# A change to a kernel

A Trainium2 kernel in Tile. Each change is traced through the code before it is run; then its result is given, and at the end why.

## The inputs

From the reference program:

~~~python
D_MODEL = 1024
BATCH = 1
SEQ = 1024
DEPTH = 1
HEAD_DIM = 64
ROPE_THETA = 10000.0
EPS = 1e-6
ATTN_SCALE = HEAD_DIM ** -0.5
Q_BLOCK = 128
DSA_HEADS = 8
DSA_Q_RANK = 256
DSA_KV_RANK = 128
IDX_HEADS = 8
IDX_DIM = 64
IDX_SCALE = IDX_HEADS ** -0.5 * IDX_DIM ** -0.5
DSA_TOPK_MAX = 256
NSA_HEADS = 8
NSA_KV_HEADS = 2
NSA_GROUP = NSA_HEADS // NSA_KV_HEADS
CMP_BLOCK = 32
CMP_STRIDE = 16
SLC_BLOCK = 64
SLC_COUNT = 16
WINDOW = 512
FORCE_BONUS = 1e4
MIX_WIDTH = DSA_HEADS * HEAD_DIM + NSA_HEADS * HEAD_DIM
IN_SIZES = (DSA_Q_RANK, DSA_KV_RANK, IDX_DIM, IDX_HEADS,
            NSA_HEADS * HEAD_DIM, 3 * 2 * NSA_KV_HEADS * HEAD_DIM, NSA_HEADS * 3)
IN_WIDTH = sum(IN_SIZES)
MEM_LEN = 256
XATTN_HEADS = 4
XATTN_HEAD_DIM = 128
D_FF = 4 * D_MODEL
kernel_name = "hybrid_dsa_nsa_memory_block"
~~~

The reference program's inputs, by name, type and shape:

~~~text
x: float32 [1, 1024, 1024]
mem: float32 [1, 256, 1024]
norm1_g: float32 [1, 1024]
w_in: float32 [1, 1024, 1760]
dsa_cq_g: float32 [1, 256]
dsa_ckv_g: float32 [1, 128]
w_dsa_uq: float32 [1, 256, 512]
w_dsa_ukv: float32 [1, 128, 128]
w_idx_q: float32 [1, 256, 512]
idx_k_ln_g: float32 [1, 64]
idx_k_ln_b: float32 [1, 64]
dsa_qn_g: float32 [1, 64]
dsa_kn_g: float32 [1, 64]
nsa_cmp_pe: float32 [1, 2, 32, 64]
w_nsa_cmp: float32 [1, 2, 32, 64, 64]
nsa_qn_g: float32 [1, 64]
nsa_kn_g: float32 [1, 3, 64]
w_out: float32 [1, 1024, 1024]
norm2_g: float32 [1, 1024]
mem_norm_g: float32 [1, 1024]
w_xq: float32 [1, 1024, 512]
w_xk: float32 [1, 1024, 512]
w_xv: float32 [1, 1024, 512]
xq_norm_g: float32 [1, 128]
xk_norm_g: float32 [1, 128]
w_xo: float32 [1, 512, 1024]
norm3_g: float32 [1, 1024]
w_ff_in: float32 [1, 1024, 4096]
w_ff_out: float32 [1, 4096, 1024]
~~~

## The kernel

This version passes the check below. Parts that the changes do not touch are left out, as marked.

~~~python
import math
from contextlib import ExitStack
import numpy as np
import concourse.bass as bass
import concourse.tile as tile
from concourse import mybir
F32 = mybir.dt.float32
F32R = mybir.dt.float32r
BF16 = mybir.dt.bfloat16
U32 = mybir.dt.uint32
I32 = mybir.dt.int32
I16 = mybir.dt.int16
U16 = mybir.dt.uint16
AF = mybir.ActivationFunctionType
ALU = mybir.AluOpType
AX = mybir.AxisListType
PSUM = bass.MemoryType.PSUM
DRAM = bass.MemoryType.DRAM
P = 128
L = 1024
DM = 1024
NT = L // P
PARTS = ((0, 4), (4, 4))
EPS = 1e-6
BIG = 1e30
TOPK = 256
IDX_SCALE = 8 ** -0.5 * 64 ** -0.5
XSCALE = 128 ** -0.5
NCMP = 63
KG = 2
NS = 4
G = 2
RINGS = {
    "p1": {"x4": 5, "st": 2, "relu": 4, "wraw": 4, "whi": 6, "wlo": 6, "c8": 4, "c4": 2, "kraw": 5, "pc": 2},
    "p2": {"x4": 5, "st": 1, "relu": 2, "whi": 4, "wlo": 4, "c8": 3, "c4": 1, "kraw": 4, "pc": 2},
    "dn": {"b4": 4, "h": 8, "relu": 2, "wraw": 2, "whi": 4, "wlo": 4},
    "res": {"b4": 4, "g": 2},
    "d2": {"b4": 2, "h": 8, "relu": 2, "whi": 4, "wlo": 4},
    "d3": {"h": 16, "relu": 2, "wraw": 4, "whi": 10, "wlo": 10},
}
PSUMS = {"p1": {"D": 4, "M": 3, "C": 1}, "main": {"S": 2, "PT": 2, "PV": 1, "D": 2, "M": 1}}
TAGS = {"p1": ("D", "M", "C"), "p2": ("D", "M", "D"), "dn": ("D", "M"), "d2": ("S", "PT"), "d3": ("D", "M")}
PLAN_HEAD = ("ag", "av")
PLAN_MAIN = ("ag",)
PLAN_TAIL = ("ag", "av")
SLC, WIN, DSA, IDX = 0, 2, 4, 5
_INS = ["x", "mem", "norm1_g", "w_in", "dsa_cq_g", "dsa_ckv_g", "w_dsa_uq", "w_dsa_ukv", "w_idx_q", "idx_k_ln_g",
# ... lines 48 to 73 left out
TC_ARGS = {"schedule_with_timeline_sim": True}
PACES = (1.35, 1.35, 1.35, 1.75, 1.75)
REST = 70.0
def drain(gen):
    for _ in gen:
        pass
# ... lines 80 to 93 left out
def merge(a, b):
    drain(beside(*a, *b))
def together(att, fill, projected):
    da = df = lead = 0.0
    tile_, need, part, pace = -1, -2, 0, PACES[0]
# ... lines 99 to 120 left out
def chain(*gens):
    for x in gens:
        yield from x
def alternate(*streams):
    streams = list(streams)
    i = 0
    while streams:
        i %= len(streams)
        w = next(streams[i], None)
        if w is None:
            streams.pop(i)
        else:
            i += 1
            yield w
def take(gen, amount):
    done = 0.0
    while done < amount:
        w = next(gen, None)
        if w is None:
            return
        done += w
        yield w
def build(nc, tc, I, C, out):
    v, s, g, te = nc.vector, nc.scalar, nc.gpsimd, nc.tensor
    ctx = ExitStack()
    W = {n: I[n][0] for n in I}
    cst = ctx.enter_context(tc.tile_pool(name="cst", bufs=1))
    dr = ctx.enter_context(tc.tile_pool(name="dr", bufs=1, space=DRAM))
    psum = {"pool": None, "n": None}
    at_pool = tc.tile_pool(name="at", bufs=1, side="right", reuse_waits="tile")
    at = at_pool.__enter__()
    sp_pool = tc.tile_pool(name="sp", bufs=1, side="right", reuse_waits="tile")
    srow = sp_pool.__enter__()
    p1_pool, p1_psum = tc.tile_pool(name="p1", bufs=1, reuse_waits="tile"), tc.tile_pool(name="ps1", bufs=1, space=PSUM)
    p1 = p1_pool.__enter__()
    psum.update(pool=p1_psum.__enter__(), n=PSUMS["p1"])
    def pst(tag, shape):
        return psum["pool"].tile(shape, F32, tag=tag, name="ps" + tag, bufs=psum["n"][tag],
                                 padded_shape=[P, 512 // int(np.prod(shape[2:]))] + list(shape[2:]))
    def ring(pool, tag, shape, dt=F32):
        n = RINGS[pool.name if isinstance(pool.name, str) else "dn"][tag]
        return pool.tile(shape, dt, tag=tag, name=tag, bufs=n)
    def row(ap):
        return ap[None, :]
    def const(name, shape, pool=cst):
        t = pool.tile(shape, F32, tag=name, name=name)
        nc.sync.dma_start(t, C[name])
        return t
    def const16(name, shape):
        t = at.tile(shape, BF16, tag=name, name=name)
        f = ring(p1, "x4", shape)
        nc.sync.dma_start(f, C[name])
        v.tensor_copy(t, f)
        return t
    def bcast(name, src, w):
        t = cst.tile([P, w], F32, tag=name, name=name)
        nc.sync.dma_start(t, src.to_broadcast([P, w]))
        return t
    def swap(x):
        return halves(x)[..., ::-1, :]
    def halves(x):
        if len(x.shape) == 2:
            return x.rearrange("p (j i) -> p j i", j=2)
        return x.rearrange("p h (j i) -> p h j i", j=2)
    def mm(o, a, b, start, stop):
        te.matmul(o, a, b, start=start, stop=stop)
    def small(pool, tag, w, dt=F32, bufs=2, p=P):
        return pool.tile([p, w], dt, tag=tag, name=tag, bufs=bufs)
    late = {"x": ring(p1, "x4", [P, DM])}
    nc.sync.dma_start(late["x"], I["x"][0, 0:P, :])
    ident = const("c_ident", [P, P])
    mhalf = cst.tile([P, 1], F32, tag="mhalf", name="mhalf")
    v.memset(mhalf, -0.5)
    def rsqrt_of(pool, ss, n, w, tag):
        ms = small(pool, tag + "ms", w)
        v.tensor_scalar(ms, ss, 1.0 / n, EPS, op0=ALU.mult, op1=ALU.add)
        r = small(pool, tag + "r", w)
        g.tensor_tensor(r, ms, mhalf[:, 0:1].to_broadcast([P, w]), op=ALU.pow)
        return r
    def split_ps(src, hi, lo):
        s.activation(hi, src, AF.Copy)
        v.tensor_tensor(lo, src, hi, op=ALU.subtract)
    plan = {"i": 0, "w": PLAN_MAIN}
    def split_w(raw, hi, lo):
        h, l = plan["w"][plan["i"] % len(plan["w"])]
        plan["i"] += 1
        if h == "a":
            s.activation(hi, raw, AF.Copy)
        elif h == "v":
            v.tensor_copy(hi, raw)
        else:
            g.tensor_scalar(hi, raw, 1.0, 1.0, op0=ALU.mult, op1=ALU.mult)
        (v if l == "v" else g).tensor_tensor(lo, raw, hi, op=ALU.subtract)
    def load_w(pool, shape, *srcs):
        raw = ring(pool, "wraw", shape)
        for dst, src in srcs:
            nc.sync.dma_start(dst(raw), src)
        hi, lo = ring(pool, "whi", shape, F32R), ring(pool, "wlo", shape, F32R)
        split_w(raw, hi, lo)
        return hi, lo
    wholes = {"i": 0}
    def load_whole(pool, shape, *srcs):
        wholes["i"] += 1
        raw = ring(pool, ("whi", "wlo")[wholes["i"] % 2], shape)
        for dst, src in srcs:
            nc.sync.dma_start(dst(raw), src)
        return [raw]
    turns = {"i": 0}
    def to_T(pool, x_t, xs, nk, turn=False):
        for c in range(0, nk, 4):
            m = min(4, nk - c)
# ... lines 232 to 241 left out
    def norm_T(pool, x_t, gb, xs):
        ss = small(at, "nss", 1)
        xn = ring(pool, "x4", [P, DM])
        s.activation(xn, x_t, AF.Square, accum_out=ss)
        r = rsqrt_of(at, ss, DM, 1, "n")
        v.scalar_tensor_tensor(xn, x_t, r[:, 0:1], gb, op0=ALU.mult, op1=ALU.mult)
        to_T(pool, xn, xs, DM // P)
    def norm_T2(pool, x_t, gb, xs):
        ss = small(pool, "nss", 1)
        s.activation(xs[0], x_t.rearrange("p (k c) -> p k c", c=P), AF.Square, accum_out=ss)
        r = rsqrt_of(pool, ss, DM, 1, "n")
        for c in range(0, DM, 512):
            xn = ring(pool, "relu", [P, 512])
            v.scalar_tensor_tensor(xn, x_t[:, c:c + 512], r[:, 0:1], gb[c // 512], op0=ALU.mult, op1=ALU.mult)
            to_T(pool, xn, [x[:, c // P:c // P + 4] for x in xs], 4)
    def weights(pool, xs, nk, wsrc, parts):
        w = sum(n for _, n in parts)
        for k0 in range(0, nk, KG):
            kn = min(KG, nk - k0)
            srcs, o = [], 0
            for c0, n in parts:
                srcs.append((lambda r, o=o, n=n: r[:, :, o:o + n],
                             wsrc[k0 * P:(k0 + kn) * P, c0:c0 + n].rearrange("(k p) n -> p k n", p=P)))
                o += n
            ws = load_w(pool, [P, kn, w], *srcs) if len(xs) == 2 else load_whole(pool, [P, kn, w], *srcs)
            for k in range(kn):
                yield [x[:, k, :] for x in ws]
    def gemm(pool, xs, nk, nt, wsrc, chunks, consume, begun=None):
        for ci, parts in enumerate(chunks):
            w = sum(n for _, n in parts)
# ... lines 272 to 285 left out
    def xT(pool, nt, whole=False):
        parts = [pool.tile([P, DM // P, nt * P], F32 if whole else F32R, tag="x" + n, name="x" + n)
                 for n in ("h" if whole else "hl")]
        return (parts, [lambda t, k, x=x: x[:, k, t * P:(t + 1) * P] for x in parts],
                lambda t: [x[:, :, t * P:(t + 1) * P] for x in parts])
    def gain(pool, src, tag="x4"):
        gb = ring(pool, tag, [P, DM])
        nc.sync.dma_start(gb, row(src).to_broadcast([P, DM]))
        return gb
    def gain2(pool, src):
        gs = [ring(pool, "h", [P, 512]) for _ in range(2)]
        for i, gb in enumerate(gs):
            nc.sync.dma_start(gb, row(src[i * 512:(i + 1) * 512]).to_broadcast([P, 512]))
        return gs
    qraw = [[[dr.tile([P, n, 256], F32, tag=f"q{k}{t}{c}", name=f"q{k}{t}{c}") for c in range(2)] for t, n in PARTS]
            for k in range(3)]
    oT_dr = [[dr.tile([P, P], F32, tag=f"o{t}{c}", name=f"o{t}{c}") for c in range(8)] for t in range(NT)]
    KX = [[dr.tile([P, 2, 256], F32R, tag=f"KX{a}{c}", name=f"KX{a}{c}") for c in range(2)] for a in range(2)]
    VX = [[dr.tile([P, 2, 256], F32R, tag=f"VX{a}{c}", name=f"VX{a}{c}") for c in range(2)] for a in range(2)]
    x2_dr = [dr.tile([P, DM], F32, tag=f"x2{t}", name=f"x2{t}") for t in range(NT)]
    ahead = {0: late["x"]}
    def load_x(x_t, t):
        return nc.sync.dma_start(x_t, I["x"][0, t * P:(t + 1) * P, :])
    def norm_ahead(pool):
        gb = gain(pool, W["norm1_g"])
        for t in range(4, 8):
            ss = small(at, "nss", 1)
            s.activation(ring(pool, "x4", [P, DM]), ahead[t], AF.Square, accum_out=ss)
            r = rsqrt_of(at, ss, DM, 1, "n")
            v.scalar_tensor_tensor(ahead[t], ahead[t], r[:, 0:1], gb, op0=ALU.mult, op1=ALU.mult)
            yield 1.0
    def project(pool, part, late, st):
# ... lines 318 to 340 left out
        KT = []
# ... lines 342 to 355 left out
        def stage_q(k, c, t, pt):
            if t == 0:
                qst[:] = [ring(pool, "st", [P, nt, 256])]
            if k != 1 and t % 2 == part:
                v.tensor_copy(qst[0][:, t, :], pt)
            else:
                s.activation(qst[0][:, t, :], pt, AF.Copy)
            if t == nt - 1:
                nc.sync.dma_start(qraw[k][part][c], qst[0])
        def consume(ci, t, pt):
            T = t0 + t
# ... lines 367 to 398 left out
            if ci in (5, 6):
                b = ci - 5
                V = st["V"][b]
                s.activation(kraw[t][:, 2 * b:2 * b + 2, :], pt[:, :128].rearrange("p (a d) -> p a d", d=64), AF.Copy)
                split_ps(pt[:, 128:256].rearrange("p (a d) -> p a d", d=64), V[:, T, :, 0, :], V[:, T, :, 1, :])
        def w_in(chunks, first, begun=None):
            return gemm(pool, xf, DM // P, nt, W["w_in"], chunks,
                        lambda ci, t, pt: consume(ci + first, t, pt), begun)
        def consume_kv(ci, t, pt):
            s.activation(kraw[t][:, DSA, :], pt[:, :64], AF.Copy)
            split_ps(pt[:, 64:128], st["Vd"][:, t0 + t, 0, :], st["Vd"][:, t0 + t, 1, :])
        def k_prep():
            for t in range(nt):
                T = t0 + t
                kr = kraw[t]
                ta = ring(pool, "relu", [P, 6, 64])
                s.activation(ta, kr, AF.Square)
                ss = small(pool, "kss", 6)
                v.tensor_reduce(ss, ta, axis=AX.X, op=ALU.add)
                r = rsqrt_of(pool, ss, 64, 6, "k")
                v.tensor_tensor(kr, kr, r[:, :, None].to_broadcast([P, 6, 64]), op=ALU.mult)
                g.tensor_tensor(kr, kr, kg[:, 0:6, :], op=ALU.mult)
                g.tensor_tensor(kr[:, IDX, :], kr[:, IDX, :], lnb, op=ALU.add)
                tb = ring(pool, "relu", [P, 6, 64])
                g.tensor_tensor(halves(ta), halves(kr), cos[:, T, None, None, :].to_broadcast([P, 6, 2, 32]), op=ALU.mult)
                v.tensor_tensor(halves(tb), swap(kr), halves(sin[:, T, :])[:, None, :, :].to_broadcast([P, 6, 2, 32]),
                                op=ALU.mult)
                kd = ring(pool, "x4", [P, 6, 2, 64])
                v.tensor_tensor(kd, ta[:, :, None, :].to_broadcast([P, 6, 2, 64]),
                                tb[:, :, None, :].to_broadcast([P, 6, 2, 64]), op=ALU.add)
                for h0, hn in ((0, 4), (4, 2)):
                    p2 = pst("M", [P, hn, P])
                    for h in range(hn):
                        te.transpose(p2[:, h, :], kd[:, h0 + h, :, :].rearrange("p b d -> p (b d)"), ident)
                    dst = st["K"][:, h0:h0 + hn, T * P:(T + 1) * P]
                    s.activation(dst, p2, AF.Copy)
                    v.tensor_tensor(dst[64:128], p2[64:128], dst[64:128], op=ALU.subtract)
                for u in range(4 if part + t == 0 else 0):
                    ahead[4 + u] = small(srow, "S", L, bufs=NS)
                    tc.keep_in_program_order(load_x(ahead[4 + u], 4 + u))
                yield 1.0
        KT += [ring(pool, "c8", [P, 2, nt * P + (0 if part else 16)]) for _ in range(2)]
        for kv in range(0 if part else 2):
            p3 = pe[:, kv, :].rearrange("p (a l) -> p a l", a=2)
            g.tensor_copy(KT[kv][0:64, :, nt * P:], p3[0:64])
            g.tensor_copy(KT[kv][64:128, :, nt * P:nt * P + 15], p3[64:128, :, 1:])
        yield from w_in([[(968, 256)]], 4, begun)
        yield from w_in([[(0, 256)], [(256, 200), (1736, 24)]], 0)
        pair_ = (w_in([[(1224, 256)], [(1480, 256)]], 5), compress(pool, part, KT, pe, st, ctab))
        yield from (alternate if part == 0 else chain)(*pair_)
        yield from gemm(pool, [lambda t, k, c=c: c[:, t, :] for c in ckv], 1, nt,
                        W["w_dsa_ukv"], [[(0, 128)]], consume_kv)
        yield from alternate(w_in([[(456, 256)], [(712, 256)]], 2), k_prep())
        ups = chain(*[gemm(pool, [lambda t, k, c=c: c[:, t, k, :] for c in cq], 2, nt,
                           W[name], [[(0, 256)], [(256, 256)]],
                           lambda ci, t, pt, k=k: stage_q(k, ci, t, pt)) for k, name in ((0, "w_dsa_uq"), (2, "w_idx_q"))])
        yield from ups if whole else alternate(ups, norm_ahead(pool))
    def compress(pool, part, KT, pe, st, ctab):
        t0, nt = PARTS[part]
        m0, nm = t0 * 8, nt * 8
        wc = W["w_nsa_cmp"].rearrange("k l d e -> k d l e")
        for kv in range(2):
            n = nm + (1 if part == 0 else 0)
            cp = pst(TAGS[pool.name][2], [P, 2, n])
            raw = ring(pool, "x4", [P, 8, 2, 64])
            for j in range(2):
# ... lines 465 to 469 left out
            cb = st["cb"][kv]
            if part == 0:
                b1 = small(pool, "cb1", 1, p=64)
                s.activation(b1, cp[64:128, 1, nm:n], AF.Copy)
                v.tensor_tensor(cb, cp[0:64, 0, nm:n], b1, op=ALU.add)
            cT = st["cT"][kv]
            s.activation(cT[:, :, m0:m0 + nm], cp[0:64, :, 0:nm], AF.Identity, bias=cb[:, 0:1])
            c1 = ring(pool, "relu", [P, 2, nm])[0:64]
            s.activation(c1, cp[64:128, :, 0:nm], AF.Copy)
            skip = 1 if part == 0 else 0
            dst = cT[:, :, m0 + skip - 1:m0 + nm - 1]
            v.tensor_tensor(dst, dst, c1[:, :, skip:], op=ALU.add)
            p2 = pst("M", [P, P])
            if kv == 0:
                te.transpose(p2[:, 0:64], cT.rearrange("p a n -> p (a n)"), ident[0:64, 0:64])
                ta = ring(pool, "relu", [P, 6, 64])
                ss = small(pool, "kcss", 1)
                s.activation(ta[:, 0, :], p2[:, 0:64], AF.Copy)
                s.activation(ta[:, 1, :], p2[:, 0:64], AF.Square, accum_out=ss)
                r = rsqrt_of(pool, ss, 64, 1, "kc")
                v.tensor_tensor(ta[:, 1, :], ta[:, 0, :], ctab[:, 0, :], op=ALU.mult)
                v.tensor_tensor(halves(ta[:, 2, :]), swap(ta[:, 0, :]), halves(ctab[:, 1, :]), op=ALU.mult)
                v.tensor_tensor(ta[:, 1, :], ta[:, 1, :], ta[:, 2, :], op=ALU.add)
                kcd = ta[:, 4:6, :]
                v.tensor_scalar(kcd, ta[:, 1:2, :].to_broadcast([P, 2, 64]), r[:, 0:1], None, op0=ALU.mult)
                p3 = pst("M", [P, 2, 64])
                te.transpose(p3.rearrange("p a n -> p (a n)"), kcd.rearrange("p a n -> p (a n)"), ident)
                Kc = st["Kc"][part] = at.tile([P, 2, 64], F32R, tag="Kc", name="Kc", bufs=len(PARTS))
                s.activation(Kc, p3, AF.Copy)
                v.tensor_tensor(Kc[64:128], p3[64:128], Kc[64:128], op=ALU.subtract)
            else:
                Vc = st["Vc"][part] = at.tile([64, 2, 2, 64], F32R, tag="Vc", name="Vc", bufs=len(PARTS))
                for gg in range(2):
                    te.transpose(p2[0:64, gg * 64:(gg + 1) * 64], cT[:, gg, :], ident[0:64, 0:64])
                split_ps(p2[0:64, :].rearrange("p (a d) -> p a d", a=2), Vc[:, :, 0, :], Vc[:, :, 1, :])
            yield 1.0
    def part_of(t):
        return max(i for i, (a, _) in enumerate(PARTS) if a <= t)
    def q_prep(aw, t, kind, hg):
        q = small(aw, "qin", 256, bufs=1).rearrange("p (h d) -> p h d", d=64)
        part = part_of(t)
        nc.sync.dma_start(q, qraw[kind][part][hg][:, t - PARTS[part][0], :].rearrange("p (h d) -> p h d", d=64))
        ta = small(aw, "qta", 256, bufs=1).rearrange("p (h d) -> p h d", d=64)
        tb = small(aw, "qtb", 256, bufs=1).rearrange("p (h d) -> p h d", d=64)
        if kind == 2:
            A, B = cos[:, t, None, None, :].to_broadcast([P, 4, 2, 32]), sin[:, t, :]
        else:
            tab = small(aw, "qtab", 128, bufs=1).rearrange("p (a d) -> p a d", d=64)
            g.tensor_tensor(halves(tab[:, 0, :]), halves(qg[:, kind, :]), cos[:, t, None, :].to_broadcast([P, 2, 32]), op=ALU.mult)
            g.tensor_tensor(tab[:, 1, :], sin[:, t, :], qgs[:, kind, :], op=ALU.mult)
            A, B = halves(tab[:, 0, :])[:, None, :, :].to_broadcast([P, 4, 2, 32]), tab[:, 1, :]
            s.activation(ta, q, AF.Square)
            ss, r = small(aw, "qss", 4), small(aw, "qr", 4)
            v.tensor_reduce(ss, ta, axis=AX.X, op=ALU.add)
            g.tensor_scalar(ss, ss, 64 * EPS, None, op0=ALU.add)
            g.tensor_tensor(r, ss, mhalf[:, 0:1].to_broadcast([P, 4]), op=ALU.pow)
            g.tensor_tensor(q, q, r[:, :, None].to_broadcast([P, 4, 64]), op=ALU.mult)
        g.tensor_tensor(halves(ta), halves(q), A, op=ALU.mult)
        v.tensor_tensor(halves(tb), swap(q), halves(B)[:, None, :, :].to_broadcast([P, 4, 2, 32]), op=ALU.mult)
        qd = small(aw, "qd", 512, bufs=1).rearrange("p (h b d) -> p h b d", h=4, b=2)
        v.tensor_tensor(qd[:, :, 0, :], ta, tb, op=ALU.add)
        g.tensor_tensor(qd[:, :, 1, :], ta, tb, op=ALU.add)
        own = ("iqh", "iql", 1) if kind == 2 else ("qh", "ql", 2)
        qh = aw.tile([P, 4, P], F32R, tag=own[0], name=own[0], bufs=own[2])
        ql = aw.tile([P, 4, P], F32R, tag=own[1], name=own[1], bufs=own[2])
        p2 = pst("PT", [P, 4, P])
        for h in range(4):
            te.transpose(p2[:, h, :], qd[:, h, :, :].rearrange("p b d -> p (b d)"), ident)
        split_ps(p2, qh, ql)
        return qh, ql
    def chunks_of(n):
        if n <= 4:
            return [(0, n)]
        a = (n + 1) // 2
        return [(0, a), (a, n - a)]
    def index_mask(aw, st, t):
        Wd = (t + 1) * P
        acc = small(aw, "isc", L, bufs=1)
        for hg in range(2):
            qh, ql = q_prep(aw, t, 2, hg)
            for h in range(4):
                for c, n in chunks_of(t + 1):
                    sp = pst("S", [P, n * P])
                    mv = st["K"][:, IDX, c * P:(c + n) * P]
                    mm(sp, qh[:, h, :], mv, True, False)
                    mm(sp, ql[:, h, :], mv, False, True)
                    r = small(aw, "ir", 512)
                    s.activation(r[:, :n * P], sp, AF.Relu)
                    dst = acc[:, c * P:(c + n) * P]
                    w = st["wi"][:, t, hg * 4 + h:hg * 4 + h + 1]
                    if hg == 0 and h == 0:
                        v.tensor_scalar(dst, r[:, :n * P], w, None, op0=ALU.mult)
                    else:
                        v.scalar_tensor_tensor(dst, r[:, :n * P], w, dst, op0=ALU.mult, op1=ALU.add)
                yield 0.15 * (t + 1)
        sc = acc[:, :Wd]
        v.tensor_tensor(acc[:, t * P:Wd], acc[:, t * P:Wd], causal[:, 384:512], op=ALU.subtract)
        bits = sc.bitcast(I16).rearrange("p (n b) -> p n b", b=2)
        mask = small(aw, "dmask", L, BF16)[:, :Wd]
        sgn = mask.bitcast(I16)
        hi, lo = small(aw, "tkh", L, U16, 1)[:, :Wd], small(aw, "tkl", L, U16, 1)[:, :Wd]
        v.tensor_scalar(sgn, bits[:, :, 1], 0.0, -1.0, op0=ALU.is_lt, op1=ALU.mult)
        v.scalar_tensor_tensor(hi.bitcast(I16), sgn, -32768, bits[:, :, 1], op0=ALU.bitwise_or, op1=ALU.bitwise_xor)
        v.tensor_tensor(lo.bitcast(I16), bits[:, :, 0], sgn, op=ALU.bitwise_xor)
        cnt, low = small(aw, "tkc", 1), small(aw, "tkf", 1)
        over, tks, need = st["tko"], st["tks"], small(aw, "tkg", 2)
        th = small(aw, "tkt", 2)
        v.memset(need[:, 0:1], 2.0 * TOPK - 1.0 - Wd)
        for half, src in enumerate((hi, lo)):
            nd = need[:, half:half + 1]
            if half == 1:
                v.tensor_scalar(low, th[:, 0:1], -1.0, None, op0=ALU.mult)
                v.tensor_scalar(mask, hi, low, None, op0=ALU.is_gt, op1=ALU.add, accum_out=cnt)
                v.tensor_scalar(nd, cnt, -2.0, 2.0 * TOPK - 1.0 - Wd, op0=ALU.mult, op1=ALU.add)
                v.scalar_tensor_tensor(lo, hi, low, lo, op0=ALU.is_equal, op1=ALU.mult)
            for b in range(15, -1, -1):
                i = 15 - b
                s.activation(mask, src, AF.Sign, bias=tks[:, i, 1:2], accum_out=over[:, 0:1])
                v.scalar_tensor_tensor(small(aw, "tkj", 3), over, nd, tks[:, i, :], op0=ALU.is_gt, op1=ALU.mult,
                                       accum_out=tks[:, i + 1, 1:2] if b else th[:, half:half + 1])
                yield 0.1
        ti = small(aw, "tki", 2, U32)
# ... lines 592 to 598 left out
        eq = hi.bitcast(BF16)
        v.tensor_scalar(mask, sc, thf, None, op0=ALU.is_gt, op1=ALU.add, accum_out=cnt)
        v.tensor_scalar(cnt, cnt, -1.0, float(TOPK), op0=ALU.mult, op1=ALU.add)
        v.tensor_scalar(eq, sc, thf, None, op0=ALU.is_equal)
        v.tensor_tensor_scan(sc, eq, eq, 0.0, op0=ALU.add, op1=ALU.bypass)
        v.scalar_tensor_tensor(eq, sc, cnt[:, 0:1], eq, op0=ALU.is_le, op1=ALU.mult)
        v.tensor_tensor(mask, mask, eq, op=ALU.add)
        v.tensor_scalar(mask, mask, 1.0, -BIG, op0=ALU.subtract, op1=ALU.mult)
        st["dm"][t] = mask
        yield 0.1
    def scores(aw, qh, ql, K, kt0, nk, mask, gate):
        sums = small(aw, "sums", 2)
        Ss = []
        for hh in range(2):
            S = small(srow, "S", L, bufs=NS)[:, :nk * P]
            mn = small(aw, "mn", 2, bufs=4)
            for i, (c, n) in enumerate(chunks_of(nk)):
                sp = pst("S", [P, n * P])
                mv = K(kt0 + c, kt0 + c + n)
                mm(sp, qh[hh], mv, True, False)
                mm(sp, ql[hh], mv, False, True)
                dst = S[:, c * P:(c + n) * P]
                m = mask(c, n)
                low = mn[:, i:i + 1]
                if m is None:
                    v.tensor_scalar(dst, sp, 1.0, mn[:, 0:1] if i else None, op0=ALU.mult, op1=ALU.min, accum_out=low)
                else:
                    v.tensor_tensor_reduce(out=dst, in0=sp, in1=m, scale=1.0, scalar=mn[:, 0:1] if i else 3e38,
                                           op0=ALU.add, op1=ALU.min, accum_out=low)
            s.activation(S, S, AF.Exp, bias=low, scale=-1.0, accum_out=sums[:, hh:hh + 1])
            Ss.append(S)
        v.reciprocal(sums, sums)
        for hh in range(2):
            g.tensor_scalar(Ss[hh], Ss[hh], sums[:, hh:hh + 1], 1.0 if gate is None else gate[:, hh:hh + 1],
                            op0=ALU.mult, op1=ALU.mult)
        return Ss
    def values(aw, pv, Ss, V, kt0, nk, first, last):
        for c in range(0, nk, 2):
            n = min(2, nk - c)
            p2 = pst("PT", [P, n, 2, P])
            for j in range(n):
                for hh, S in enumerate(Ss):
                    te.transpose(p2[:, j, hh, :], S[:, (c + j) * P:(c + j + 1) * P], ident)
            ph = aw.tile([P, 2, 2, P], F32R, tag="ph", name="ph", bufs=2)[:, :n]
            pl = aw.tile([P, 2, 2, P], F32R, tag="pl", name="pl", bufs=2)[:, :n]
            split_ps(p2, ph, pl)
            for j in range(n):
                kt = c + j
                vv = V(kt0 + kt)
                mm(pv, vv, ph[:, j], first and kt == 0, False)
                mm(pv, vv, pl[:, j], False, last and kt == nk - 1)
    def finish(aw, t, c, pv):
        oc = small(aw, "oc", 256)[0:64].rearrange("p (h q) -> p h q", h=2)
        s.activation(oc, pv[64:128], AF.Copy)
        v.tensor_tensor(oc, pv[0:64], oc, op=ALU.add)
        nc.sync.dma_start(oT_dr[t][c].rearrange("(h d) q -> d h q", h=2), oc)
    def pair(qh, ql, p):
        i = 2 * p
        return [qh[:, i + a, :] for a in range(2)], [ql[:, i + a, :] for a in range(2)]
    def causal_mask(t):
        return lambda c, n: causal[:, 512 - n * P:] if c + n == t + 1 else None
    def gate_of(st, t, h0, n, br):
        return st["gi"][:, t, :].rearrange("p (h b) -> p h b", b=3)[:, h0:h0 + n, br]
    def nsa(aw, st, t):
        kt0 = max(0, t - 4)
        def win_mask(c, n):
            if kt0 + c + n == t + 1:
                return causal[:, 512 - n * P:]
            return window[:, :n * P] if c == 0 and t >= 4 else None
        def cmp_scores(q, hg, p):
            a = pair(*q, p)
            sp = pst("S", [P, 2, 64])
            S = small(aw, "cS", P).rearrange("p (h n) -> p h n", h=2)
            mn, sums = small(aw, "cmn", 2), small(aw, "csum", 2)
            for h in range(2):
                mm(sp[:, h, :], a[0][h], st["Kc"][part_of(t)][:, hg, :], True, False)
                mm(sp[:, h, :], a[1][h], st["Kc"][part_of(t)][:, hg, :], False, True)
            for h in range(2):
                v.tensor_tensor_reduce(out=S[:, h, :], in0=sp[:, h, :], in1=cmask[:, t, :], scale=1.0, scalar=1e29,
                                       op0=ALU.add, op1=ALU.min, accum_out=mn[:, h:h + 1])
            for h in range(2):
                s.activation(S[:, h, :], S[:, h, :], AF.Exp, bias=mn[:, h:h + 1], scale=-1.0,
                             accum_out=sums[:, h:h + 1])
            v.tensor_scalar(sums, sums, 1e-30, None, op0=ALU.max)
            v.reciprocal(sums, sums)
            gate = gate_of(st, t, hg * 4 + 2 * p, 2, 0)
            for h in range(2):
                g.tensor_scalar(S[:, h, :], S[:, h, :], sums[:, h:h + 1], gate[:, h:h + 1], op0=ALU.mult, op1=ALU.mult)
            return S
        def cmp_values(pv, hg, S):
            p2 = pst("PT", [64, 2, P])
            for h in range(2):
                te.transpose(p2[:, h, :], S[:, h, :], ident)
            ph = aw.tile([P, 2, 2, P], F32R, tag="ph", name="cph", bufs=2)[0:64, 0]
            pl = aw.tile([P, 2, 2, P], F32R, tag="pl", name="cpl", bufs=2)[0:64, 0]
            split_ps(p2, ph, pl)
            vc = st["Vc"][part_of(t)][:, hg, :, :].rearrange("p l d -> p (l d)")
            mm(pv, vc, ph, True, False)
            mm(pv, vc, pl, False, False)
        for hg in range(2):
            units = []
            for p in range(2):
                acc = []
                def start(S, acc=acc, hg=hg):
                    acc.append(pst("PV", [P, 2, P]))
                    cmp_values(acc[0], hg, S)
                units.append((0.3, lambda q, hg=hg, p=p: cmp_scores(q, hg, p), 0.9, start))
                for b, (kt, mk) in enumerate(((0, causal_mask(t)), (kt0, win_mask))):
                    nk = t + 1 - kt
                    def sc(q, b=b, kt=kt, mk=mk, nk=nk, hg=hg, p=p):
                        return scores(aw, *pair(*q, p), lambda c, e: st["K"][:, 2 * b + hg, c * P:e * P], kt, nk, mk,
                                      gate_of(st, t, hg * 4 + 2 * p, 2, b + 1))
                    def va(Ss, b=b, kt=kt, nk=nk, hg=hg, p=p, acc=acc):
                        values(aw, acc[0], Ss, lambda k: st["V"][b][:, k, hg, :, :].rearrange("p l d -> p (l d)"),
                               kt, nk, False, b == 1)
                        if b == 1:
                            finish(aw, t, 4 + hg * 2 + p, acc[0])
                    units.append((0.25 * nk, sc, 0.45 * nk, va))
            yield (lambda hg=hg: q_prep(aw, t, 1, hg)), units
    def dsa(aw, st, t):
        for hg in range(2):
            units = []
            for p in range(2):
                def sc(q, p=p):
                    mk = causal_mask(t)
                    if t >= 2:
                        mk = lambda c, n: st["dm"][t][:, c * P:(c + n) * P]
                    return scores(aw, *pair(*q, p), lambda c, e: st["K"][:, DSA, c * P:e * P], 0, t + 1, mk, None)
                def va(Ss, hg=hg, p=p):
                    pv = pst("PV", [P, 2, P])
                    values(aw, pv, Ss, lambda k: st["Vd"][:, k, :, :].rearrange("p l d -> p (l d)"), 0, t + 1, True, True)
                    finish(aw, t, hg * 2 + p, pv)
                units.append((0.25 * (t + 1), sc, 0.45 * (t + 1), va))
            yield (lambda hg=hg: q_prep(aw, t, 0, hg)), units
    def attention(aw, st):
        groups = [(t, x) for t in range(NT) for x in chain(nsa(aw, st, t), dsa(aw, st, t))]
        q = groups[0][1][0]()
        late = None
        for i, (t, (_, units)) in enumerate(groups):
            nq = None
            for j, (ws, sc, wv, va) in enumerate(units):
                Ss = sc(q)
                done = t if late is None else late[3]
                yield done, ws
                if late is not None:
                    late[1](late[2])
                    yield done, late[0]
                late = (wv, va, Ss, t)
                if j == len(units) // 2 - 1 and i + 1 < len(groups):
                    nq = groups[i + 1][1][0]()
                    yield t, 0.7
# ... lines 750 to 752 left out
    def tile_work(t):
        return 4 * (1.2 + 0.7 * (t + 1) + 0.7 * min(t + 1, 5)) + 4 * 0.7 * (t + 1) + 2.8
    def attend(aw, st):
        main = attention(aw, st)
        held = []
        def of_tile(t):
            while True:
                x = held.pop() if held else next(main, None)
                if x is None:
                    return
                if x[0] > t:
                    held.append(x)
                    return
                yield x[1]
# ... lines 767 to 785 left out
        def consume_v(ci, t, pt):
            hl = ring(pool, "h", [P, 2, 256], F32R)
            split_ps(pt, hl[:, 0, :], hl[:, 1, :])
            for a in range(2):
                g.dma_start(VX[a][ci][:, t, :], hl[:, a, :])
# ... lines 791 to 806 left out
    def residual_add(x2):
        def add_to(ci, t, pt):
            w = pt.shape[-1]
            dst = x2[t][:, ci * w:(ci + 1) * w]
            v.tensor_tensor(dst, pt, dst, op=ALU.add)
        return add_to
    def between(pool, t0, nt, x2s, keep, res=None, then=None):
# ... lines 814 to 896 left out
            def add_to(ci, t, pt):
                cs = slice(ci * 256, (ci + 1) * 256)
                v.tensor_tensor(kept[t][:, cs], pt, x2[t][:, cs], op=ALU.add)
        last = gemm(pool, [lambda t, k: xo[:, k, t * P:(t + 1) * P]], 4, nt, W["w_xo"], four, add_to)
        yield from alternate(last, then()) if then else last
        for t in range(nt):
            if keep:
                x2s[t0 + t] = x2[t]
            elif t0 + t not in x2s:
                nc.sync.dma_start(x2_dr[t0 + t], x2[t])
    def pre_norms(pool, made, x2s):
        made["x"] = xT(pool, 4)
        made["g"] = gain2(pool, W["norm3_g"])
# ... lines 910 to 925 left out
        for c in range(2):
# ... lines 927 to 929 left out
            yield 0.5
    def mlp(pool, t0, nt, x2s, made):
        x2 = []
        for t in range(nt):
# ... lines 934 to 986 left out
    def mlp_tail(pool, res, x2s, t0, gb3):
        x2 = {}
        (xh, xl), _, xt_of = xT(pool, 4)
        def start(t):
            if t0 + t in x2s:
                x2[t] = x2s[t0 + t]
            else:
                x2[t] = ring(res, "b4", [P, DM])
                nc.sync.dma_start(x2[t], x2_dr[t0 + t])
            norm_T2(pool, x2[t], gb3, xt_of(t))
# ... lines 997 to 1017 left out
        def down(pt, hs, ws, us):
            for f, ((hh, hl), (wh, wl)) in enumerate(zip(hs, ws)):
                mm(pt, hh[:, us], wh, f == 0, False)
                mm(pt, hh[:, us], wl, False, False)
                mm(pt, hl[:, us], wh, False, f == len(hs) - 1)
        def group(f4, ts, last):
# ... lines 1024 to 1033 left out
            for c in range(2):
# ... lines 1035 to 1044 left out
                for t in ts:
                    pt = pst(TAGS[pool.name][0], [P, 512])
                    down(pt, hs, ws, slice((t - ts[0]) * P, (t - ts[0] + 1) * P))
                    v.tensor_tensor(x2[t][:, cs], pt, x2[t][:, cs], op=ALU.add)
                    if last:
                        nc.sync.dma_start(out[0, (t0 + t) * P:(t0 + t + 1) * P, cs], x2[t][:, cs])
# ... lines 1051 to 1062 left out
    def pe_stack():
        pe = p1.tile([P, 2, 32], F32, tag="pe", name="pe")
        pe2 = ring(p1, "relu", [P, 2, 2, 64])
        for j in range(2):
            nc.sync.dma_start(pe2[0:32, :, j, :], W["nsa_cmp_pe"].rearrange("k l d -> l k d"))
        pp = pst("M", [P, 2, 32])
        for kv in range(2):
            te.transpose(pp[:, kv, :], pe2[0:32, kv, :, :].rearrange("p a d -> p (a d)"), ident[0:32, 0:32])
        s.activation(pe, pp, AF.Copy)
        return pe
    st = {
        "K": at.tile([P, 6, L], F32R, tag="K", name="K"),
        "V": [at.tile([P, NT, 2, 2, 64], F32R, tag=f"V{b}", name=f"V{b}") for b in range(2)],
        "Vd": at.tile([P, NT, 2, 64], F32R, tag="Vd", name="Vd"),
        "Kc": {},
        "Vc": {},
        "cT": [at.tile([64, 2, 64], F32, tag=f"cT{kv}", name=f"cT{kv}") for kv in range(2)],
        "cb": [at.tile([64, 1], F32, tag=f"cb{kv}", name=f"cb{kv}") for kv in range(2)],
        "wi": at.tile([P, NT, 8], F32, tag="wi", name="wi"),
        "gi": at.tile([P, NT, 24], F32, tag="gi", name="gi"),
        "dm": {},
        "ix": set(),
    }
    st["tks"] = at.tile([P, 16, 3], F32, tag="tks", name="tks")
    st["tko"] = at.tile([P, 3], F32, tag="tko", name="tko")
# ... lines 1088 to 1092 left out
    for kv in range(2):
        v.memset(st["cT"][kv], 0.0)
    plan["w"] = PLAN_HEAD
    head = project(p1, 0, late, st)
    for _ in range(PARTS[0][1]):
        next(head)
    cos = const("c_cos", [P, NT, 32], at)
    sin = const("c_sin", [P, NT, 64], at)
    qg = at.tile([P, 3, 64], F32, tag="qg", name="qg")
    nc.sync.dma_start(qg[:, 0, :], row(W["dsa_qn_g"]).to_broadcast([P, 64]))
    nc.sync.dma_start(qg[:, 1, :], row(W["nsa_qn_g"]).to_broadcast([P, 64]))
    nc.sync.dma_start(qg[:, 2, :], W["nsa_kn_g"][0:1].to_broadcast([P, 64]))
    v.tensor_scalar(qg[:, 0:2, :], qg[:, 0:2, :], -1.0, None, op0=ALU.mult)
    qgs = at.tile([P, 3, 64], F32, tag="qgs", name="qgs")
# ... lines 1107 to 1110 left out
    cmask = const16("c_cmask", [P, NT, 64])
# ... lines 1112 to 1116 left out
    psum.update(pool=ctx.enter_context(tc.tile_pool(name="ps", bufs=1, reuse_waits="tile", space=PSUM)), n=PSUMS["main"])
    aw_pool = tc.tile_pool(name="aw", bufs=1, side="right", reuse_waits="tile")
    dn_pool = tc.tile_pool(name="dn", bufs=1, reuse_waits="tile")
    aw = aw_pool.__enter__()
    projected = []
    late["x2s"] = {}
    def fill():
        for part in range(1, len(PARTS)):
            with tc.tile_pool(name="p2", bufs=1, reuse_waits="tile") as p2:
# ... lines 1126 to 1132 left out
        x2s, made = {}, {}
# ... lines 1134 to 1143 left out
    res_pool = tc.tile_pool(name="res", bufs=1, side="right", reuse_waits="tile")
# ... lines 1145 to 1148 left out
    d2_pool = tc.tile_pool(name="d2", bufs=1, side="right", reuse_waits="tile")
# ... lines 1150 to 1156 left out
    with tc.tile_pool(name="d3", bufs=1, reuse_waits="tile") as d3:
# ... lines 1158 to 1160 left out
def kernel(**inputs):
# ... lines 1162 to 1165 left out
    for name in _INS:
        a = np.ascontiguousarray(inputs[name])
        arrays[f"in_{name}_dram"] = a
        I[name] = nc.dram_tensor(f"in_{name}_dram", a.shape, mybir.dt.from_np(a.dtype), kind="ExternalInput").ap()
    for name, a in shape_constants().items():
        a = np.ascontiguousarray(a)
        arrays[f"in_{name}_dram"] = a
        C[name] = nc.dram_tensor(f"in_{name}_dram", a.shape, mybir.dt.from_np(a.dtype), kind="ExternalInput").ap()
    out = nc.dram_tensor("out_0_dram", (1, L, DM), F32, kind="ExternalOutput").ap()
# ... lines 1175 to 1179 left out
~~~

## The check

Each version is built for the chip and then run in the instruction-level simulator with its race detector on. The run must end, and the outputs must be finite and agree with the reference within bounds. A version can fail by a data race, a semaphore race, a deadlock, NaN or inf, wrong values, a read of memory that it has not written, or a refusal by the build. The simulator fills memory that was never written with NaN and refuses most reads of bytes that still belong to an earlier tile. Tile gives a tile its slot at its first write; tiles of one tag take their slots in the order in which the code first writes them, while other ready work may be reordered; a deadlock over slots is found when the kernel is built.

## Change 1, to the kernel above

~~~diff
--- before.py
+++ after.py
@@ -27,6 +27,7 @@
 IDX_SCALE = 8 ** -0.5 * 64 ** -0.5
 XSCALE = 128 ** -0.5
 NCMP = 63
+KC = 64
 KG = 2
 NS = 4
 G = 2
@@ -426,11 +427,11 @@
                 kd = ring(pool, "x4", [P, 6, 2, 64])
                 v.tensor_tensor(kd, ta[:, :, None, :].to_broadcast([P, 6, 2, 64]),
                                 tb[:, :, None, :].to_broadcast([P, 6, 2, 64]), op=ALU.add)
-                for h0, hn in ((0, 4), (4, 2)):
+                for h0, hn in ((0, 2), (2, 4)):
                     p2 = pst("M", [P, hn, P])
                     for h in range(hn):
                         te.transpose(p2[:, h, :], kd[:, h0 + h, :, :].rearrange("p b d -> p (b d)"), ident)
-                    dst = st["K"][:, h0:h0 + hn, T * P:(T + 1) * P]
+                    dst = st["K"][:, :, T * P:(T + 1) * P] if h0 else st["Ks"][:, :, KC + T * P:KC + (T + 1) * P]
                     s.activation(dst, p2, AF.Copy)
                     v.tensor_tensor(dst[64:128], p2[64:128], dst[64:128], op=ALU.subtract)
                 for u in range(4 if part + t == 0 else 0):
@@ -494,14 +495,19 @@
                 v.tensor_scalar(kcd, ta[:, 1:2, :].to_broadcast([P, 2, 64]), r[:, 0:1], None, op0=ALU.mult)
                 p3 = pst("M", [P, 2, 64])
                 te.transpose(p3.rearrange("p a n -> p (a n)"), kcd.rearrange("p a n -> p (a n)"), ident)
-                Kc = st["Kc"][part] = at.tile([P, 2, 64], F32R, tag="Kc", name="Kc", bufs=len(PARTS))
+                if part == 0:
+                    Kc = st["Ks"][:, :, 0:KC]
+                else:
+                    Kc = st["Kc"] = at.tile([P, 2, 64], F32R, tag="Kc", name="Kc")
                 s.activation(Kc, p3, AF.Copy)
                 v.tensor_tensor(Kc[64:128], p3[64:128], Kc[64:128], op=ALU.subtract)
             else:
-                Vc = st["Vc"][part] = at.tile([64, 2, 2, 64], F32R, tag="Vc", name="Vc", bufs=len(PARTS))
+                Vc = st["Vc"][part] = at.tile([P, 2, 2, 64], F32R, tag="Vc", name="Vc", bufs=len(PARTS))
+                cd = ring(pool, "relu", [P, 2, 2, 64])[0:64]
+                g.tensor_copy(cd, cT[:, :, None, :].to_broadcast([64, 2, 2, 64]))
                 for gg in range(2):
-                    te.transpose(p2[0:64, gg * 64:(gg + 1) * 64], cT[:, gg, :], ident[0:64, 0:64])
-                split_ps(p2[0:64, :].rearrange("p (a d) -> p a d", a=2), Vc[:, :, 0, :], Vc[:, :, 1, :])
+                    te.transpose(p2[:, gg * 64:(gg + 1) * 64], cd[:, gg, :, :].rearrange("p a n -> p (a n)"), ident[0:64, 0:64])
+                split_ps(p2.rearrange("p (a d) -> p a d", a=2), Vc[:, :, 0, :], Vc[:, :, 1, :])
             yield 1.0
     def part_of(t):
         return max(i for i, (a, _) in enumerate(PARTS) if a <= t)
@@ -550,7 +556,7 @@
             for h in range(4):
                 for c, n in chunks_of(t + 1):
                     sp = pst("S", [P, n * P])
-                    mv = st["K"][:, IDX, c * P:(c + n) * P]
+                    mv = st["K"][:, IDX - WIN, c * P:(c + n) * P]
                     mm(sp, qh[:, h, :], mv, True, False)
                     mm(sp, ql[:, h, :], mv, False, True)
                     r = small(aw, "ir", 512)
@@ -606,17 +612,26 @@
         v.tensor_scalar(mask, mask, 1.0, -BIG, op0=ALU.subtract, op1=ALU.mult)
         st["dm"][t] = mask
         yield 0.1
-    def scores(aw, qh, ql, K, kt0, nk, mask, gate):
+    def chunks_cmp(n):
+        if n <= 3:
+            return [(0, n)]
+        a = 2 if n < 6 else 3
+        return [(0, a)] + [(a + c, m) for c, m in chunks_of(n - a)]
+    def scores(aw, qh, ql, K, kt0, nk, mask, gate, first=None):
         sums = small(aw, "sums", 2)
         Ss = []
         for hh in range(2):
             S = small(srow, "S", L, bufs=NS)[:, :nk * P]
-            mn = small(aw, "mn", 2, bufs=4)
-            for i, (c, n) in enumerate(chunks_of(nk)):
-                sp = pst("S", [P, n * P])
-                mv = K(kt0 + c, kt0 + c + n)
+            mn = small(aw, "mn", 3, bufs=4)
+            for i, (c, n) in enumerate(chunks_cmp(nk) if first else chunks_of(nk)):
+                lead = KC if first and i == 0 else 0
+                sp = pst("S", [P, lead + n * P])
+                mv = K(kt0 + c, kt0 + c + n, lead)
                 mm(sp, qh[hh], mv, True, False)
                 mm(sp, ql[hh], mv, False, True)
+                if lead:
+                    first(hh, sp[:, :lead])
+                    sp = sp[:, lead:]
                 dst = S[:, c * P:(c + n) * P]
                 m = mask(c, n)
                 low = mn[:, i:i + 1]
@@ -659,61 +674,67 @@
         return lambda c, n: causal[:, 512 - n * P:] if c + n == t + 1 else None
     def gate_of(st, t, h0, n, br):
         return st["gi"][:, t, :].rearrange("p (h b) -> p h b", b=3)[:, h0:h0 + n, br]
+    def keys(plane):
+        if plane < WIN:
+            return lambda c, e, lead: st["Ks"][:, plane, KC + c * P - lead:KC + e * P]
+        return lambda c, e, lead: st["K"][:, plane - WIN, c * P:e * P]
     def nsa(aw, st, t):
         kt0 = max(0, t - 4)
         def win_mask(c, n):
             if kt0 + c + n == t + 1:
                 return causal[:, 512 - n * P:]
             return window[:, :n * P] if c == 0 and t >= 4 else None
-        def cmp_scores(q, hg, p):
-            a = pair(*q, p)
-            sp = pst("S", [P, 2, 64])
-            S = small(aw, "cS", P).rearrange("p (h n) -> p h n", h=2)
-            mn, sums = small(aw, "cmn", 2), small(aw, "csum", 2)
+        class Compressed:
+            def __init__(self, hg, p):
+                self.gate = gate_of(st, t, hg * 4 + 2 * p, 2, 0)
+                self.S = small(aw, "cS", 2 * P, bufs=1).rearrange("p (h a n) -> p h a n", h=2, a=2)
+                self.e = self.S[:, :, 1, :]
+                self.mn, self.sums = small(aw, "cmn", 2), small(aw, "csum", 2)
+            def head(self, h, sp):
+                v.tensor_tensor_reduce(out=self.e[:, h, :], in0=sp, in1=cmask[:, t, :], scale=1.0, scalar=1e29,
+                                       op0=ALU.add, op1=ALU.min, accum_out=self.mn[:, h:h + 1])
+                s.activation(self.e[:, h, :], self.e[:, h, :], AF.Exp, bias=self.mn[:, h:h + 1], scale=-1.0,
+                             accum_out=self.sums[:, h:h + 1])
+            def weigh(self):
+                v.tensor_scalar(self.sums, self.sums, 1e-30, None, op0=ALU.max)
+                v.reciprocal(self.sums, self.sums)
+                for h in range(2):
+                    g.tensor_scalar(self.S[:, h, :, :], self.e[:, h, None, :].to_broadcast([P, 2, 64]),
+                                    self.sums[:, h:h + 1], self.gate[:, h:h + 1], op0=ALU.mult, op1=ALU.mult)
+        def cmp_values(pv, hg, S):
+            p2 = pst("PT", [P, 2, P])
             for h in range(2):
-                mm(sp[:, h, :], a[0][h], st["Kc"][part_of(t)][:, hg, :], True, False)
-                mm(sp[:, h, :], a[1][h], st["Kc"][part_of(t)][:, hg, :], False, True)
-            for h in range(2):
-                v.tensor_tensor_reduce(out=S[:, h, :], in0=sp[:, h, :], in1=cmask[:, t, :], scale=1.0, scalar=1e29,
-                                       op0=ALU.add, op1=ALU.min, accum_out=mn[:, h:h + 1])
-            for h in range(2):
-                s.activation(S[:, h, :], S[:, h, :], AF.Exp, bias=mn[:, h:h + 1], scale=-1.0,
-                             accum_out=sums[:, h:h + 1])
-            v.tensor_scalar(sums, sums, 1e-30, None, op0=ALU.max)
-            v.reciprocal(sums, sums)
-            gate = gate_of(st, t, hg * 4 + 2 * p, 2, 0)
-            for h in range(2):
-                g.tensor_scalar(S[:, h, :], S[:, h, :], sums[:, h:h + 1], gate[:, h:h + 1], op0=ALU.mult, op1=ALU.mult)
-            return S
-        def cmp_values(pv, hg, S):
-            p2 = pst("PT", [64, 2, P])
-            for h in range(2):
-                te.transpose(p2[:, h, :], S[:, h, :], ident)
-            ph = aw.tile([P, 2, 2, P], F32R, tag="ph", name="cph", bufs=2)[0:64, 0]
-            pl = aw.tile([P, 2, 2, P], F32R, tag="pl", name="cpl", bufs=2)[0:64, 0]
-            split_ps(p2, ph, pl)
-            vc = st["Vc"][part_of(t)][:, hg, :, :].rearrange("p l d -> p (l d)")
-            mm(pv, vc, ph, True, False)
-            mm(pv, vc, pl, False, False)
+                te.transpose(p2[:, h, :], S[:, h, :, :].rearrange("p a n -> p (a n)"), ident)
+            ph = aw.tile([P, 2, 2, P], F32R, tag="ph", name="cph", bufs=2)[:, 0]
+            s.activation(ph, p2, AF.Copy)
+            v.tensor_tensor(ph[64:128], p2[64:128], ph[64:128], op=ALU.subtract)
+            mm(pv, st["Vc"][part_of(t)][:, hg, :, :].rearrange("p l d -> p (l d)"), ph, True, False)
         for hg in range(2):
             units = []
             for p in range(2):
                 acc = []
-                def start(S, acc=acc, hg=hg):
-                    acc.append(pst("PV", [P, 2, P]))
-                    cmp_values(acc[0], hg, S)
-                units.append((0.3, lambda q, hg=hg, p=p: cmp_scores(q, hg, p), 0.9, start))
                 for b, (kt, mk) in enumerate(((0, causal_mask(t)), (kt0, win_mask))):
                     nk = t + 1 - kt
                     def sc(q, b=b, kt=kt, mk=mk, nk=nk, hg=hg, p=p):
-                        return scores(aw, *pair(*q, p), lambda c, e: st["K"][:, 2 * b + hg, c * P:e * P], kt, nk, mk,
-                                      gate_of(st, t, hg * 4 + 2 * p, 2, b + 1))
-                    def va(Ss, b=b, kt=kt, nk=nk, hg=hg, p=p, acc=acc):
+                        if t == PARTS[1][0] and (hg, p, b) == (0, 0, 0):
+                            s.activation(st["Ks"][:, :, 0:KC], st["Kc"], AF.Copy)
+                        cmp = Compressed(hg, p) if b == 0 else None
+                        Ss = scores(aw, *pair(*q, p), keys(2 * b + hg), kt, nk, mk,
+                                    gate_of(st, t, hg * 4 + 2 * p, 2, b + 1), cmp and cmp.head)
+                        if cmp:
+                            cmp.weigh()
+                        return Ss, cmp
+                    def va(made, b=b, kt=kt, nk=nk, hg=hg, p=p, acc=acc):
+                        Ss, cmp = made
+                        if b == 0:
+                            acc.append(pst("PV", [P, 2, P]))
+                            cmp_values(acc[0], hg, cmp.S)
                         values(aw, acc[0], Ss, lambda k: st["V"][b][:, k, hg, :, :].rearrange("p l d -> p (l d)"),
                                kt, nk, False, b == 1)
                         if b == 1:
                             finish(aw, t, 4 + hg * 2 + p, acc[0])
-                    units.append((0.25 * nk, sc, 0.45 * nk, va))
+                    more = (0.3, 0.9) if b == 0 else (0.0, 0.0)
+                    units.append((0.25 * nk + more[0], sc, 0.45 * nk + more[1], va))
             yield (lambda hg=hg: q_prep(aw, t, 1, hg)), units
     def dsa(aw, st, t):
         for hg in range(2):
@@ -723,7 +744,7 @@
                     mk = causal_mask(t)
                     if t >= 2:
                         mk = lambda c, n: st["dm"][t][:, c * P:(c + n) * P]
-                    return scores(aw, *pair(*q, p), lambda c, e: st["K"][:, DSA, c * P:e * P], 0, t + 1, mk, None)
+                    return scores(aw, *pair(*q, p), keys(DSA), 0, t + 1, mk, None)
                 def va(Ss, hg=hg, p=p):
                     pv = pst("PV", [P, 2, P])
                     values(aw, pv, Ss, lambda k: st["Vd"][:, k, :, :].rearrange("p l d -> p (l d)"), 0, t + 1, True, True)
@@ -1071,10 +1092,10 @@
         s.activation(pe, pp, AF.Copy)
         return pe
     st = {
-        "K": at.tile([P, 6, L], F32R, tag="K", name="K"),
+        "Ks": at.tile([P, 2, KC + L], F32R, tag="Ks", name="Ks"),
+        "K": at.tile([P, 4, L], F32R, tag="K", name="K"),
         "V": [at.tile([P, NT, 2, 2, 64], F32R, tag=f"V{b}", name=f"V{b}") for b in range(2)],
         "Vd": at.tile([P, NT, 2, 64], F32R, tag="Vd", name="Vd"),
-        "Kc": {},
         "Vc": {},
         "cT": [at.tile([64, 2, 64], F32, tag=f"cT{kv}", name=f"cT{kv}") for kv in range(2)],
         "cb": [at.tile([64, 1], F32, tag=f"cb{kv}", name=f"cb{kv}") for kv in range(2)],
~~~

### Trace

1. Hunks in order.
   - `KC = 64` is new.
   - `k_prep` groups the planes as (0,2) and (2,4). The first group goes to `Ks`, columns KC+T*128 on; the second goes to `K`, now four planes.
   - `compress`: part 0's Kc becomes `Ks[:, :, 0:KC]`, and part 1 gets one `Kc` tile. `Vc` grows to 128 partitions, and a `cd` tile joins tag `relu`.
   - `index_mask` reads plane `IDX - WIN`.
   - `scores` gains `chunks_cmp`, `first`, `lead` and a three-wide `mn`.
   - `keys` maps planes to tiles.
   - `nsa`: `Compressed` replaces `cmp_scores`; `cmp_values` uses one matmul; a group has 4 units instead of 6; a copy `Kc` -> `Ks` runs at t = 4.
   - `dsa` uses `keys(DSA)`.
   - `st` gets `Ks` [P,2,1088] and `K` [P,4,1024].

2. Plane numbering. Old planes are SLC 0-1, WIN 2-3, DSA 4, IDX 5. The group (2,4) transposes kd heads 2..5 into `K[:, :, ...]` planes 0..3. Readers: WIN b=1 gives plane 2+hg, so `K[hg]`; DSA gives `K[2]`; IDX-WIN = 3. All match. The PSUM tile [P,4,128] is 512 fp32, one bank, as the old (0,4) group was. For T=0 the `Ks` target is columns 64..191; for T=7 it is 960..1087, the end of the tile.

3. Does the combined moving operand read the right columns? `st["Ks"][:, plane, KC + c * P - lead:KC + e * P]` with c=0, lead=64 starts at column 0 and has 64+n*128 columns. `chunks_cmp`: n=1,2,3 give one chunk, at most 448 columns; 4 -> (0,2),(2,2); 5 -> (0,2),(2,3); 6 -> (0,3),(3,3); 7 -> (0,3),(3,4); 8 -> (0,3),(3,3),(6,2). Largest widths are 448 and 512, so every piece fits one bank, which the Trainium skill's PSUM page limits to 512 output columns. The start flag is set once per bank tile, over its whole width, so no second group opens in that bank.

4. Who writes columns 0..63 before tile 0's first read? `compress` in part 0 does `s.activation(Kc, p3, AF.Copy)` on the slice, then the subtraction on partitions 64..127; part 0 is projected before attention. The bytes are covered under the name `Ks`.

5. The swap at t=4: `s.activation(st["Ks"][:, :, 0:KC], st["Kc"], AF.Copy)`, inside the first `sc` of tile 4. Could tile 3 still need part 0's columns? All tile 3 `sc` calls are traced earlier; the pending `va` touches S, `Vd` or `V`, not keys. Tile orders the copy after earlier reads and before the later matmuls. Is `st["Kc"]` assigned by then? The old unit read `st["Kc"][1]` at the same place, and `q_prep` of tile 4 reads part 1's `qraw` still earlier. `together` and `attend` are partly left out, but the demand has not moved forward. Both sides are F32R [P,2,64], so values already rounded pass unchanged.

6. `mn` with three chunks at t=7. Chunk 2 is seeded with `mn[:, 0:1]`, not `mn[:, 1:2]`. So `low` is min(chunk 0, chunk 2) and chunk 1's minimum is dropped. Does that break the softmax? `bias=low, scale=-1.0` computes exp(low - S); a `low` above the true minimum scales numerator and `sums` alike. q and k are RMS-normalised with the 1/8 scale folded in, so for ordinary gains scores stay near 8 in size and exponents below about 16. The result is finite and the normalisation cancels it.

7. Chunk 1 at n=8 is unmasked with i=1: `v.tensor_scalar(dst, sp, 1.0, mn[:, 0:1] if i else None, op0=ALU.mult, op1=ALU.min, accum_out=low)`. Did the earlier code reach this form? There, the second chunk always ended at t+1 and was causal, or carried the DSA mask; so the pointer-seed branch is newly taken, on t=7, slc branch only. If the scalar seeds the reduction, `dst` keeps the scores. If it were applied element by element, `dst` would be clipped to chunk 0's minimum and row tile 7 would be wrong. The printed use `v.tensor_scalar(mask, sc, thf, None, op0=ALU.is_gt, op1=ALU.add, accum_out=cnt)` shows op1 as the reduction with the element output left at op0's result, which favours the seed reading. The Trainium skill does not say. This remains a residual risk rather than a finding.

8. `Compressed.S` is [P,2,2,64] with `e` at a=1. `weigh` reads `e` broadcast over a and writes both copies in one GpSimd instruction. Pass a=0 writes only the other copy; pass a=1 reads each element before overwriting it. Placing `e` at a=1 is what makes this sound. Partitions are not crossed between Q7 cores.

9. Slot of `cS`, bufs=1. Order in `attention`: sc(p0,b0), sc(p0,b1), va(p0,b0), sc(p1,b0). `cmp_values` in va(p0,b0) transposes S before the next head writes, so no cycle. Tag `S`, 4 slots: two consecutive `sc` calls hold 4 and the `va` frees 2 before the third, as dsa units do. `PV`, one bank: taken in va b=0, finished in va b=1, before the next take.

10. `cmp_values`. Transposing [128 q, (a n)] puts the weights twice on partitions 0..63 and 64..127. `ph` is rounded on all 128, then the upper half becomes p2 minus rounded: the low part. `Vc` holds the values on both halves, so the single matmul sums hi and lo. It opens pv with start True; `values(..., False, b == 1)` continues it and closes in b=1. The removed `cpl` needs no replacement.

11. `Vc`: `cd` copies cT [64,2,64] twice along a free dimension; the transpose of `cd[:, gg]` [64,128] gives [128,64] into p2 columns gg*64. Both halves of p2 are fully written before `split_ps`. GpSimd touches only SBUF here. In p2 `relu` has 2 slots: per kv the sequence is c1, ta, c1, cd, each tile dead before the one two later. At 256 fp32 it is below `ta`'s 384, so the ring does not grow.

12. Space: K plus Ks gains 128 fp32 (512 B), and Kc drops from two 512 B slots to one. `cS` is 2x128 before and 1x256 after. `mn` grows by 4 B a tile, which the padding of its slots to 32 B absorbs. Growth is negligible.

13. Forecast: no definite fault on a printed line. Planes, columns, banks, slots and the in-place broadcast all close. The riskiest new access to shared data is the overwrite of `Ks[:, :, 0:KC]` at t=4, closed by its place in the first `sc` of that tile. The remaining doubt is the newly taken seeded `tensor_scalar` at n=8, which would show as wrong values. A pass is expected.

Verdict before the run: it passes the check (chance of passing: 73 in 100).

### Result

The version produced NaN or inf.

~~~text
NonfiniteError: dt.float32@S_13988_set:[[1024, 128], [1, 1024]]_acted has 2 nonfinite elements, 0.00152587890625%
~~~

## Trying a fix

The message names an S tile, 128 by 1024 float32, as written by an activation; 2 of 131072 elements are nonfinite. Only eight key tiles, t=7, give that width, and only the slc branch uses `chunks_cmp`: (0,3), (3,3), (6,2). Chunk 2 is seeded from `mn[:, 0:1]`, so `low` omits columns 384 to 767. Step 6 found this but trusted a bound that holds only for ordinary gains. An entry there more than about 88 below `low` overflows `Exp`; a NaN `low` would spoil a whole row, not two elements. The third chunk set it off. `low` must be the minimum over all chunks, so each masked chunk takes its predecessor's. The unmasked later chunk gets a plain reduction and a separate minimum, leaving `dst` unclipped on either reading of step 7.

~~~diff
--- before.py
+++ after.py
@@ -637,7 +637,9 @@
                 low = mn[:, i:i + 1]
                 if m is None:
-                    v.tensor_scalar(dst, sp, 1.0, mn[:, 0:1] if i else None, op0=ALU.mult, op1=ALU.min, accum_out=low)
+                    v.tensor_scalar(dst, sp, 1.0, None, op0=ALU.mult, op1=ALU.min, accum_out=low)
+                    if i:
+                        v.tensor_tensor(low, low, mn[:, i - 1:i], op=ALU.min)
                 else:
-                    v.tensor_tensor_reduce(out=dst, in0=sp, in1=m, scale=1.0, scalar=mn[:, 0:1] if i else 3e38,
+                    v.tensor_tensor_reduce(out=dst, in0=sp, in1=m, scale=1.0, scalar=mn[:, i - 1:i] if i else 3e38,
                                            op0=ALU.add, op1=ALU.min, accum_out=low)
             s.activation(S, S, AF.Exp, bias=low, scale=-1.0, accum_out=sums[:, hh:hh + 1])
~~~

With three chunks `mn` now carries the running minimum through columns 0, 1 and 2, so every exponent `low - S` is at most zero and `Exp` cannot overflow. With two chunks the seed is still `mn[:, 0:1]`. The added minimum works on [P, 1] slices of one tile and takes no slot. The remaining risk is a second fault, hidden until now, in the copy at t=4 or in the compressed values; neither shows one on a recount. Chance of passing: 86 in 100.

The patched version passed the check.

The run confirms that chaining the minima removes the nonfinite values; the patched version was not run on a chip. It cures the fault and keeps all of the change, at the price of one small Vector instruction per unmasked later chunk. Seed line and separate minimum were run together here, and the run does not decide step 7's question. No other printed place needs mending.

## Why change 1 failed

The rule comes from the code: `bias=low, scale=-1.0` is safe for any scores only if `low` takes in the minimum of the whole row. Here the last chunk's `low` is the bias, so the minima of all earlier chunks have to reach it.

Before the change `chunks_of` gave at most two chunks. The seed `mn[:, 0:1]` was then the only predecessor's minimum, so `low` covered the row.

A chip would likely be harmed too: the Trainium skill's activation page says exp overflows far positive (not run).

The trace in hindsight. Step 6 went wrong. It found the dropped minimum, then excused it with "for ordinary gains scores stay near 8 in size". That size was assumed. `q_prep` multiplies q by `qg`, and `k_prep` multiplies the keys by `kg`; normalisation alone bounds a score near 8, but the gains scale it without any printed limit. The cancellation argument holds only while exp stays finite.

Step 13 then listed no definite fault and left the doubt on step 7's seeded `tensor_scalar`. That doubt pointed to the wrong line for this failure: clipping chunk 1 to chunk 0's minimum would give wrong values, but each element that it lowers becomes chunk 0's minimum, which the last `low` takes in, so it could not cause the overflow.

Step 11 also miscounts: one `c1` and one `ta` belong to kv 0, one `c1` and one `cd` to kv 1, not four tiles per kv.

To carry over. When a change splits a softmax row into more chunks than before, check that the minimum or maximum used in the exponent takes in every chunk, whether it is chained from chunk to chunk or combined at the end. Do not excuse a lost extreme with a score bound that depends on unprinted gains.
